# A change to a kernel

A Trainium2 kernel in raw Bass. Each change is traced through the code before it is run; then its result is given, and at the end why.

## The inputs

From the reference program:

~~~python
D_MODEL = 1024
BATCH = 1
SEQ = 512
DEPTH = 2
N_A_LAYERS = DEPTH // 2
N_B_LAYERS = DEPTH - N_A_LAYERS
PLE_DIM = 256
NORM_EPS = 1e-6
DN_HEADS = 8
DN_DK = 128
DN_DV = 128
DN_CONV = 4
DN_CHUNK = 64
DN_QK = DN_HEADS * DN_DK
DN_V = DN_HEADS * DN_DV
DN_IN = 2 * DN_QK + 2 * DN_V + 2 * DN_HEADS
DIL_CONFIGS = ((128, 1), (512, 4), (2048, 16))
N_ATT_GROUPS = len(DIL_CONFIGS)
HEAD_DIM = 128
Q_PER_GROUP = 4
KV_PER_GROUP = 2
Q_REP = Q_PER_GROUP // KV_PER_GROUP
ATT_BLOCK = 128
ALIBI_MAX = 8.0
Q_WIDTH = N_ATT_GROUPS * Q_PER_GROUP * HEAD_DIM
KV_WIDTH = N_ATT_GROUPS * 2 * KV_PER_GROUP * HEAD_DIM
ATT_OUT = Q_PER_GROUP * HEAD_DIM
MOE_GROUPS = 4
MOE_EXPERTS_PER_GROUP = 8
MOE_EXPERTS = MOE_GROUPS * MOE_EXPERTS_PER_GROUP
MOE_TOPK = 2
MOE_HIDDEN = 512
MOE_BLOCK = 128
kernel_name = 'yoco_deltanet_dilated_hmoe'
~~~

The reference program's inputs, by name, type and shape:

~~~text
x: float32 [1, 512, 1024]
p: float32 [2, 1, 512, 256]
a_norm: float32 [1, 1024]
a_w_in: float32 [1, 1024, 4112]
a_conv: float32 [1, 4, 3072]
a_A_log: float32 [1, 8]
a_dt_bias: float32 [1, 8]
a_o_norm: float32 [1, 128]
a_w_out: float32 [1, 1024, 1024]
kv_norm: float32 [1024]
w_kv: float32 [1024, 1536]
k_norm: float32 [3, 128]
b_norm: float32 [1, 1024]
b_w_q: float32 [1, 1024, 1536]
b_q_norm: float32 [1, 3, 128]
b_w_out: float32 [1, 512, 1024]
ffn_norm: float32 [2, 1024]
w_router_group: float32 [2, 1024, 4]
b_router_group: float32 [2, 4]
w_router_expert: float32 [2, 1024, 32]
b_router_expert: float32 [2, 32]
w1: float32 [2, 32, 1024, 512]
w3: float32 [2, 32, 1024, 512]
w2: float32 [2, 32, 512, 1024]
ple_norm: float32 [2, 1024]
w_ple_gate: float32 [2, 1024, 1024]
w_ple_proj: float32 [2, 256, 1024]
~~~

## The kernel

This version passes the check below. Parts that the changes do not touch are left out, as marked.

~~~python
from contextlib import ExitStack
import concourse.bass as bass
from concourse import mybir
import numpy as np
F32 = mybir.dt.float32
BF16 = mybir.dt.bfloat16
F32R = mybir.dt.float32r
I32 = mybir.dt.int32
ACT = mybir.ActivationFunctionType
ALU = mybir.AluOpType
AX = mybir.AxisListType
P = 128
D = 1024
SEQ = 512
NT = SEQ // P
DC = D // P
HALF = 512
EPS = 1e-6
PLE = 256
HEADS, DK = 8, 128
CONV = 4
QKV = 3 * HEADS * DK
GROUPS, QPG, KVPG, HD = 3, 4, 2, 128
# ... lines 24 to 33 left out
RING = 6
# ... lines 35 to 50 left out
class Ring:
    def __init__(self, buf, landed):
        self.buf, self.landed = buf, landed
        self.free, self.takes = [None] * RING, [0] * RING
    def load(self, sp, slot, dst, src):
        if self.free[slot]:
            sp.wait_ge(*self.free[slot])
        sp.dma_start(dst, src).then_inc(self.landed[slot], 16)
    def arrived(self, pe, slot, i=0):
        pe.wait_ge(self.landed[slot], (self.takes[slot] + 1 + i) * 16)
    def taken(self, slot, sem, value):
        self.takes[slot] += 1
        self.free[slot] = (sem, value)
    def flat(self, slot, n=4096):
        return self.buf[:, slot, 0:n]
# ... lines 66 to 77 left out
def slot_memory(k, slot):
    if slot < RING:
        return k.ring[:, slot, :]
    return k.ring2[:, slot - RING, :] if slot < RING + 2 else k.ring3[:, slot - RING - 2, :]
def pieces_in_slot(slot):
    return (PAIRS * PIECES - 1 - slot) // SLOTS_IN_RING + 1
def load_expert_pair(k, layer, pair, load):
    for m, w in enumerate((k.w1, k.w3, k.w2)):
        for half in range(2):
            load(2 * m + half, w[layer, half][bass.ds(pair, 1), :, :].rearrange("q p x -> (q p) x"))
def prefetch_experts(sp, k, layer, slots=range(RING)):
# ... lines 89 to 99 stand in the diff
        if piece == m:
            sp.dma_start(slot_memory(k, piece_slot(1, m)[0]), src).then_inc(k.landed_more[m], 16)
    sp.wait_ge(*dead)
    load_expert_pair(k, layer, 1, load)
def gate(k, layer, half):
    w = (k.ring3[:, 0, :], k.R.flat(GATE))[half].rearrange("p (c n) -> p c n", c=DC)
    return w, k.w_gate[layer].rearrange("(p c) n -> p c n", c=DC)[:, :, half * HALF:(half + 1) * HALF]
# ... lines 107 to 126 left out
def norm_scalar_rows(act, k, s, arrived=None, tiles=range(0, NT, 2)):
    for t in tiles:
        if arrived:
            act.wait_ge(*arrived[t])
# ... lines 131 to 145 left out
def norm_vector_rows(dve, k, s, arrived=None, tiles=range(1, NT, 2)):
    for t in tiles:
        if arrived:
            dve.wait_ge(*arrived[t])
# ... lines 150 to 153 left out
    dve.tensor_scalar(k.var[:, :], k.ss[:, :], 1.0 / D, EPS, ALU.mult, ALU.add).then_inc(s.var, 1)
# ... lines 155 to 164 left out
def variance(dve, k, s, by_scalar, by_vector):
    dve.wait_ge(s.ss_odd, by_vector)
    dve.wait_ge(s.ss, by_scalar)
    dve.tensor_scalar(k.var[:, :], k.ss[:, :], 1.0 / D, EPS, ALU.mult, ALU.add).then_inc(s.var, 1)
# ... lines 169 to 223 left out
def input_vector(dve, k, g):
    for a in range(NT // PAIR):
# ... lines 226 to 231 left out
        dve.tensor_scalar(k.var[:, t:t + PAIR], k.ss[:, t:t + PAIR], 1.0 / D, EPS, ALU.mult, ALU.add).then_inc(g.var, 1)
# ... lines 233 to 279 left out
def gates_pool(pool, k, g):
# ... lines 281 to 283 left out
    for j in range(1, PARTS):
        if j > 1:
            pool.wait_ge(g.folds, j - 1)
        pool.tensor_tensor(k.folded[:, :], first, k.ident[:, part_of(j)], ALU.add).then_inc(g.folds, 1)
# ... lines 288 to 347 left out
OUT_BANKS = (0, 1, 5, 6, 3, 4, 2, 7)
# ... lines 349 to 354 left out
def load_half_head(k, h, what):
    half = k.R.flat(what).rearrange("p (b x) -> p b x", b=2)[:, h % 2, :]
    return half, k.w_heads[h, what]
def delta_semaphores(k):
    s = Net()
# ... lines 360 to 372 stand in the diff
    return s
def invert_blocks(pool, k, s, g):
    part = slice(64 * g, 64 * (g + 1))
    L = k.Lb[part, :].rearrange("p (i j) -> p i j", i=BLOCK)
    T = k.Tb[part, :].rearrange("p (i j) -> p i j", i=BLOCK)
# ... lines 378 to 392 left out
def delta(k, loads, following):
    g = gate_semaphores(k)
    done, added = k.sem("dn_done"), k.sem("dn_added")
    s = delta_semaphores(k)
    R = k.R
    bank = k.bank
# ... lines 399 to 407 left out
    low, high = slice(0, P // 2), slice(P // 2, P)
    sides = ((slice(0, P), slice(0, P)), (low, high))
    with nc_block(k) as block:
        @block.tensor
        def _(pe):
            def queries_keys(h):
                pe.wait_ge(s.qk_landed[h % 2], 16 * (h // 2 + 1))
                w = load_half_head(k, h, 0)[0].rearrange("p (c j n) -> p c j n", c=DC, j=2)
                for j in range(2):
                    if h:
                        pe.wait_ge(s.conv, 2 * h - 1 + j)
                    for c in range(DC):
# ... lines 420 to 422 left out
                        if c == DC - 1:
                            m.then_inc(s.proj_qk, 1)
                        yield
            def values_gates(h):
                pe.wait_ge(s.vz_landed[h % 2], 16 * (h // 2 + 1))
                w = load_half_head(k, h, 1)[0].rearrange("p (c j n) -> p c j n", c=DC, j=2)
                for j in range(2):
# ... lines 430 to 433 left out
                    for c in range(DC):
                        m = pe.matmul(bank[j][:, :], w[:, c, j, :], k.xnT[:, c, :], start=(c == 0), stop=(c == DC - 1))
                        if c == DC - 1:
                            m.then_inc(s.proj_vz, 1)
# ... lines 438 to 446 stand in the diff
                pe.wait_ge(s.conv_v, HEADS)
                yield from unit(0, range(HEADS - 2))
                pe.wait_ge(s.sil_z, HEADS)
                yield from unit(1, range(HEADS - 2))
                pe.wait_ge(s.og, HEADS - 1)
                for u in range(2):
                    yield from unit(u, (HEADS - 2,))
                pe.wait_ge(s.Ts, HEADS)
                yield from unit(2, range(HEADS - 1))
                pe.wait_ge(s.nW, HEADS)
# ... lines 457 to 460 left out
            def keys(h, rest):
                q, kk = k.qk[:, h % 2, 0, :], k.qk[:, h % 2, 1, :]
                take(rest, DC)
                for j in range(2):
                    if h == 0 and j == 0:
                        pe.wait_ge(g.cb, 1)
                    pe.wait_ge(s.low, 2 * h + j + 1)
# ... lines 468 to 487 left out
            def squares_of(h):
                pe.wait_ge(s.olow, h + 1)
                wait(pe, s.ln_o, h)
                sum_of_squares(pe, k, bank[2], 0).then_inc(s.oss, 1)
            def recur(h, rest):
# ... lines 493 to 501 left out
                for l in range(JOINS):
# ... lines 503 to 511 left out
                    if l:
                        for t in range(NT):
                            last = pe.transpose(bank[5][low, t * P // 2:(t + 1) * P // 2], V[low, t, low], k.ident[low, low])
                        last.then_inc(s.Z, 1)
# ... lines 516 to 519 left out
                    if l:
                        pe.wait_ge(s.Ts, h + 1)
# ... lines 522 to 530 left out
                last.then_inc(s.W, 1)
                wait(pe, s.og, h)
                for t in range(NT):
                    last = pe.matmul(tile(bank[3], t), V[:, t, :], k.vb[:, t, :], start=True, stop=(t == 0),
                                     skip_group_check=True)
                    if t:
                        pe.wait_ge(s.nW, h + 1)
                        pe.wait_ge(s.St, 3 * h + t)
# ... lines 539 to 542 left out
                    pe.wait_ge(s.us, 4 * h + t + 1)
                    if t < NT - 1:
                        pe.matmul(tile(bank[4], t), k.kd[:, t, :], k.us[:, t, :], start=True,
                                  stop=True).then_inc(s.dS, 1)
# ... lines 547 to 569 left out
                recur(h, values_gates(h + 1))
            rest = early_units()
            recur(HEADS - 1, rest)
# ... lines 573 to 579 stand in the diff
            pe.wait_ge(s.og, HEADS)
            for u in range(2 * NT):
                for last in unit(u, (HEADS - 1,) if u <= EARLY else range(HEADS)):
                    pass
# ... lines 584 to 592 stand in the diff
                which, h = at
                tap = lambda n: k.conv_w[:, which, h * CONV + n:h * CONV + n + 1]
                dve.wait_ge(*arrived)
                dve.tensor_scalar(out, x[:, :], tap(CONV - 1), None, ALU.mult).then_inc(s.cstep, 1)
                for n in range(1, CONV):
                    dve.wait_ge(s.cstep, stepped + n)
                    ins = dve.scalar_tensor_tensor(out[:, n:], x[:, 0:SEQ - n], tap(CONV - 1 - n), out[:, n:],
                                                   ALU.mult, ALU.add)
# ... lines 601 to 609 left out
            def keys(h):
# ... lines 611 to 613 left out
                for j in range(2):
                    dve.wait_ge(s.sq, 2 * h + j + 1)
                    low_square(dve, k, k.sqr[:, j, :], j).then_inc(s.low, 1)
# ... lines 617 to 646 left out
            def low_output(h):
                dve.wait_ge(s.osq, h + 1)
                low_square(dve, k, k.osq[:, :], 0).then_inc(s.olow, 1)
            def tokens(h):
                wait(dve, s.X, JOINS * h)
                wait(dve, s.W, h)
                wait(dve, s.dS, 3 * h)
# ... lines 654 to 665 left out
            def outputs(h):
                dve.wait_ge(s.rn_o, h + 1)
                dve.scalar_tensor_tensor(k.og[:, :], bank[7][:, :], k.g_o[:, 0:1], k.rnorm[:, 2, :], ALU.mult,
                                         ALU.mult).then_inc(s.og_step, 1)
                dve.wait_ge(s.og_step, h + 1)
                dve.tensor_tensor(k.oT[:, h, :], k.og[:, :], k.vz[:, h % 2, 1, :], ALU.mult).then_inc(s.og, 1)
            def recur(h):
                T, V = k.T[:, h % 2, :, :], k.V[:, h % 2, :, :]
                for l in range(JOINS):
# ... lines 675 to 681 left out
                    else:
                        dve.wait_ge(s.Z, h + 1)
                        dve.tensor_copy(T[low, :, low], bank[5][low, 0:NT * P // 2].rearrange("p (t n) -> p t n", t=NT)).then_inc(
# ... lines 685 to 692 left out
                for t in range(NT - 1):
                    dve.wait_ge(s.dS, 3 * h + t + 1)
                    new, old = k.state[:, t % 2, :], k.state[:, (t - 1) % 2, :]
                    if t == 0:
                        dve.tensor_copy(new, tile(bank[4], 0)).then_inc(s.St, 1)
                    else:
                        dve.wait_ge(s.St, 3 * h + t)
                        dve.scalar_tensor_tensor(new, old, head_of(k.eGlast, h)[:, t:t + 1], tile(bank[4], t),
                                                 ALU.mult, ALU.add).then_inc(s.St, 1)
# ... lines 702 to 720 left out
            for u in range(2 * NT):
                dve.wait_ge(done, u + 1)
                out = k.H[:, u % NT, u // NT * HALF:(u // NT + 1) * HALF]
                dve.tensor_tensor(out, out, bank[OUT_BANKS[u]][:, :], ALU.add).then_inc(added, 1)
        @block.scalar
        def _(act):
# ... lines 727 to 737 left out
            def silu_vz(h):
                if h >= 2:
                    act.wait_ge(s.v_turned, h - 1)
                    act.wait_ge(s.og, h - 1)
                act.wait_ge(s.conv_v, h + 1)
                act.activation(k.vz[:, h % 2, 0, :], k.cv[:, 2, :], ACT.Silu).then_inc(s.sil_v, 1)
                act.wait_ge(s.proj_vz, 2 * h + 2)
                act.activation(k.vz[:, h % 2, 1, :], bank[1][:, :], ACT.Silu).then_inc(s.sil_z, 1)
# ... lines 746 to 764 left out
            def root(h):
                act.wait_ge(s.oss, h + 1)
                act.activation(k.rnorm[:, 2, :], bank[2][:, :], ACT.Ln, bias=k.eps[:, 0:1],
                               scale=1.0 / DK).then_inc(s.ln_o, 1)
                act.wait_ge(s.ln_o, h + 1)
                act.activation(k.rnorm[:, 2, :], k.rnorm[:, 2, :], ACT.Exp, scale=-0.5).then_inc(s.rn_o, 1)
            def recur(h):
                if h:
                    root(h - 1)
                act.wait_ge(s.W, h + 1)
                act.activation(k.nWT[:, :], bank[6][:, :], ACT.Copy, scale=-1.0).then_inc(s.nW, 1)
                for t in range(NT):
                    act.wait_ge(s.u, 4 * h + t + 1)
                    act.activation(k.us[:, t, :], tile(bank[3], t), ACT.Copy).then_inc(s.us, 1)
                act.wait_ge(s.o, h + 1)
                act.activation(k.sq_high[:, 0, :], bank[7][:, :], ACT.Square)
                act.activation(k.osq[:, :], bank[7][:, :], ACT.Square).then_inc(s.osq, 1)
# ... lines 782 to 794 left out
        def _(pool):
            gates_pool(pool, k, g)
            pool.memset(k.Tb[:, :], 0.0).then_inc(s.init, 1)
            pool.wait_ge(s.init, 1)
            pool.memset(k.Tb[:, 0:BLOCK * BLOCK:BLOCK + 1], 1.0).then_inc(s.init, 1)
# ... lines 800 to 802 left out
        def _(sp):
            per = P // BLOCK
            def weights(h, what):
                landed = (s.qk_landed, s.vz_landed)[what]
                if h >= 2:
                    sp.wait_ge((s.proj_qk, s.proj_vz)[what], 2 * (h - 1))
                dst, src = load_half_head(k, h, what)
                sp.dma_start(dst, src).then_inc(landed[h % 2], 16)
# ... lines 811 to 816 left out
            def gather(group):
                sp.wait_ge(s.exported, 16 * per * GROUP * (group + 1))
                sp.dma_start(k.Lb[64 * group:64 * (group + 1), :], k.L_blocks[group]).then_inc(s.blocks, 16)
            def scatter(group):
                sp.wait_ge(s.flipped, group + 1)
                for which, src in ((0, k.Tb), (1, k.Lb)):
                    for r in range(per):
# ... lines 824 to 827 left out
                        sp.dma_start(out, src[at:at + 16, :].rearrange("p (i j) -> p i j", i=BLOCK)).then_inc(s.returned, 16)
            def inverse(h):
                if h % GROUP == 0:
                    sp.wait_ge(s.returned, 16 * 2 * per * (h // GROUP + 1))
                if h >= 2:
                    sp.wait_ge(s.u, 4 * (h - 1))
# ... lines 834 to 843 stand in the diff
                for which in range(2):
                    sp.dma_start(k.inverses[which, h].rearrange("t i n -> i t n"),
                                 four(k.zeros[:, :])).then_inc(s.zeroed, 16)
            weights(2, 0)
            for h in range(HEADS - 1):
                export(h)
                if h + 3 < HEADS:
# ... lines 851 to 857 stand in the diff
            inverse(1)
            export(HEADS - 1)
            gather(1)
            for h in range(2, HEADS):
                weights(h, 1)
# ... lines 863 to 870 stand in the diff
    s = norm_semaphores(k, tag)
    (s.proj, s.sq, s.sums, s.ln, s.rn, s.out, s.scaled, s.vproj, s.v, s.xh, s.xh_odd, s.xq, s.low) = (
        k.sem(f"{tag}_{name}") for name in
        ("proj", "sq", "sums", "ln", "rn", "out", "scaled", "vproj", "v", "xh", "xh_odd", "xq", "low"))
    return s
def attend_semaphores(k):
    s = Net()
    (s.S, s.biased, s.peak, s.exp, s.inv, s.prob, s.turned, s.PTa, s.PTb, s.O, s.out, s.dist, s.w_out, s.done,
     s.added) = (
# ... lines 880 to 883 left out
def square(act, k, s, n, bank):
    act.wait_ge(s.proj, n + 1)
# ... lines 886 to 889 left out
def low_head(pool, k, s, n):
    pool.wait_ge(s.sq, n + 1)
    low_square(pool, k, k.sqr[:, n % 2, :], n % 2).then_inc(s.low, 1)
# ... lines 893 to 907 left out
        out, bank, rnorm = in_residues(out), residues(bank[:, :]), residues(rnorm)
    else:
        bank = bank[:, :]
    dve.scalar_tensor_tensor(out, bank, gain, rnorm, ALU.mult, ALU.mult).then_inc(s.out, 1)
class Keys:
    def __init__(self, k, s):
        self.k, self.s = k, s
        self.heads = GROUPS * KVPG
# ... lines 916 to 919 left out
    def tensor(self, pe):
        k, s, bank = self.k, self.s, self.k.bank
        def sums(j):
            pe.wait_ge(s.low, j + 1)
# ... lines 924 to 942 left out
        for j in range(KVPG):
            project(j, slice(AHEAD * P, SEQ)).then_inc(s.proj, 1)
        sums(0)
        for j in range(KVPG, self.heads):
# ... lines 947 to 950 left out
            project(j, slice(0, SEQ)).then_inc(s.proj, 1)
# ... lines 952 to 954 left out
        for n, (strided, d) in enumerate(self.units()):
# ... lines 956 to 967 left out
            last.then_inc(s.vproj, 1)
    def scalar(self, act):
        k, s, bank = self.k, self.s, self.k.bank
        act.activation(k.xn_last[:, HALF:], k.H[:, AHEAD, HALF:], ACT.Square, accum_out=k.ss[:, 0:1]).then_inc(s.ss, 1)
# ... lines 972 to 974 left out
        act.activation(k.xn_last[:, 0:HALF], k.H[:, AHEAD, 0:HALF], ACT.Copy, scale=k.rstd[:, AHEAD:NT]).then_inc(s.xn_odd, 1)
# ... lines 976 to 991 left out
    def vector(self, dve):
        k, s, bank = self.k, self.s, self.k.bank
        dve.wait_ge(s.ss, 1)
        dve.tensor_tensor(k.ss[:, AHEAD:NT], k.ss[:, AHEAD:NT], k.ss[:, 0:1], ALU.add).then_inc(s.ss_odd, 1)
        dve.wait_ge(s.ss_odd, 1)
        dve.tensor_scalar(k.var[:, AHEAD:NT], k.ss[:, AHEAD:NT], 1.0 / D, EPS, ALU.mult, ALU.add).then_inc(s.var, 1)
# ... lines 998 to 1000 left out
        dve.tensor_scalar(k.xn_last[:, HALF:], k.H[:, AHEAD, HALF:], k.rstd[:, AHEAD:NT], None, ALU.mult).then_inc(s.xn, 1)
        dve.wait_ge(s.turned, 1)
        low = bank[6][:, :].rearrange("p (c n) -> p c n", c=4)
        dve.tensor_tensor(k.xnT[:, 0:4, AHEAD * P:], low, bcast(k.g_kv[:, 0:4], 2, P), ALU.mult).then_inc(s.xnT, 1)
        dve.tensor_copy(k.xhT[:, 0:4, AHEAD * P:], low).then_inc(s.xh, 1)
# ... lines 1006 to 1008 left out
        for n, (strided, d) in enumerate(self.units()):
            dve.wait_ge(s.vproj, n + 1)
# ... lines 1011 to 1015 left out
def attention(k, preceding, load_out, following):
    kv, q, s = feature_semaphores(k, "kf"), feature_semaphores(k, "qf"), attend_semaphores(k)
    keys = Keys(k, kv)
    bank, R = k.bank, k.R
    blocks = [(qh, d) for qh in range(QPG) for d in range(4)]
# ... lines 1021 to 1027 stand in the diff
    def gain_of(n):
        return k.g_kq[:, 1, n % GROUPS:n % GROUPS + 1]
    def head_of_query(n):
        return n % GROUPS * QPG + n // GROUPS
    def place(u):
        return u // 2, u % 2
    with nc_block(k) as block:
        @block.tensor
        def _(pe):
            def sums(n):
                pe.wait_ge(q.low, n + 1)
                wait(pe, q.ln, n)
                sum_of_squares(pe, k, bank[SUMS], n % 2).then_inc(q.sums, 1)
            def project(n, chunks):
# ... lines 1042 to 1048 left out
                for c in chunks:
                    if n == 0:
                        pe.wait_ge(kv.xq, c + 1)
                    if n == 2 and c == 0:
                        pe.wait_ge(kv.v, 2 * NT)
                    last = pe.matmul(bank_of(n)[:, :], w[:, c, :], k.xhT[:, c, :], start=(c == 0), stop=(c == DC - 1))
                    if c == DC - 1:
                        last.then_inc(q.proj, 1)
                    if n and c == 3:
# ... lines 1058 to 1064 stand in the diff
                    if c == last:
                        ins.then_inc(s.done, 1)
            def scores(b):
                qh, d = blocks[b]
                head, tokens = qh // 2, slice(d * P, (d + 1) * P)
                pe.wait_ge(q.out, GROUPS * (qh + 1))
                wait(pe, s.biased, 2 * b)
                pe.matmul(bank[FULL][:, :], k.qT[:, qh, tokens], k.kT[:, head, :], start=True, stop=True)
                for g in (1, 2):
                    last = pe.matmul(bank[NEAR][:, (g - 1) * P:g * P], k.qT[:, g * QPG + qh, tokens],
# ... lines 1075 to 1082 left out
            def combine(b):
                qh, d = blocks[b]
                head = qh // 2
# ... lines 1086 to 1088 left out
                for n in range(6):
                    v = k.V[:, 0, n] if n < 4 else k.V[:, n - 3, d]
                    weights = k.PTa[:, n * P:(n + 1) * P] if n < 4 else k.PTb[:, (n - 4) * P:(n - 3) * P]
                    last = pe.matmul(bank[OUT][:, 0:P], v[:, head * HD:(head + 1) * HD], weights, start=(n == 0),
# ... lines 1093 to 1095 left out
            for g in range(GROUPS):
                R.takes[3 + g] += 1
            s.dist_landed = (R.landed[5], (R.takes[5] + 1) * 16)
            pe.wait_ge(kv.out, keys.heads)
# ... lines 1100 to 1113 stand in the diff
                        pe.wait_ge(s.out, HALVES)
                    if unit >= 2:
                        pe.wait_ge(s.added, unit - 1)
                    output(bank[unit % 2], unit, (0, 1), 0, 1)
                if b >= 0:
                    combine(b)
                if head < LAST:
                    project(head, range(DC // 2, DC))
                if b + 2 < NB:
                    scores(b + 2)
            pe.wait_ge(s.biased, 2 * NB)
            for u in range(3):
                output(bank[FINAL[u]], u, (2,), 2, 3)
# ... lines 1127 to 1139 stand in the diff
                scaled_head(dve, k, q, n, k.qT[:, head_of_query(n), :], bank_of(n), gain_of(n), True)
            def biased(b):
                qh, d = blocks[b]
# ... lines 1143 to 1146 left out
                dve.scalar_tensor_tensor(sc[:, 0:SEQ], k.dist[:, 3 - d:3 - d + SEQ], -slope(0, qh),
                                         bank[FULL][:, :], ALU.mult, ALU.add)
                for g in (1, 2):
# ... lines 1150 to 1152 left out
                    last.then_inc(s.biased, 1)
            def peak(b):
                dve.wait_ge(s.biased, 2 * b + 2)
# ... lines 1156 to 1161 left out
                dve.tensor_scalar(k.sc[:, b % 2, :], k.sc[:, b % 2, :], k.inv[:, b % 2:b % 2 + 1], None,
                                  ALU.mult).then_inc(s.prob, 1)
            def add(out_bank, u, times):
# ... lines 1165 to 1171 stand in the diff
            dve.tensor_scalar(k.g_kq[:, 1, :], k.g_kq[:, 1, :], HD ** -0.5, None, ALU.mult).then_inc(q.scaled, 1)
            dve.wait_ge(q.scaled, 1)
            for n in range(2):
                scaled(n)
            dve.wait_ge(*s.dist_landed)
            for b in range(-2, NB):
                if 0 <= b + 1 < NB:
                    biased(b + 1)
# ... lines 1180 to 1182 left out
                    dve.tensor_copy(k.PTb[:, :], bank[TURNED_NEAR][:, 0:2 * P]).then_inc(s.PTb, 1)
                if 0 <= b + 1 < NB:
                    peak(b + 1)
# ... lines 1186 to 1195 stand in the diff
                act.wait_ge(s.peak, b + 1)
                sc = k.sc[:, b % 2, :]
# ... lines 1198 to 1221 left out
        def _(pool):
            for n in range(keys.heads):
                low_head(pool, k, kv, n)
            for n in range(LAST):
                low_head(pool, k, q, n)
        @block.sync
# ... lines 1228 to 1234 stand in the diff
    (s.stored, s.tokens, s.logits, s.gdiff, s.gexp, s.ediff, s.eexp, s.chosen, s.ranks, s.most, s.steps, s.places,
     s.parts, s.extra, s.sums, s.cleared, s.both, s.even, s.odd, s.blank, s.p, s.product, s.kept) = (
# ... lines 1237 to 1300 left out
def route_vector(dve, k, s, layer):
# ... lines 1302 to 1346 left out
    dve.tensor_tensor(k.M[:, :, :], k.oh1[:, :, :], k.oh2[:, :, :], ALU.add).then_inc(s.chosen, 1)
# ... lines 1348 to 1352 left out
def route_pool(pool, k, s):
    pool.memset(k.by_expert[32:ODD, :], 0.0).then_inc(s.cleared, 1)
    pool.wait_ge(s.cleared, 1)
    pool.tensor_tensor(k.both[:, :], k.ident[:, 0:LOGITS], k.ident[:, ODD:ODD + LOGITS], ALU.add).then_inc(s.both, 1)
# ... lines 1357 to 1391 left out
     s.spread, s.added, s.fetching) = (
# ... lines 1393 to 1397 left out
def build_slots(dve, k, s, pair, i, alone=False):
# ... lines 1399 to 1403 left out
    dve.tensor_tensor(
        k.slot1h[:, :, :].rearrange("p t (e n) -> p t e n", e=2), bcast(ranks, 3, SLOTS),
        bcast(bcast(k.iota, 1, 2), 1, NT), ALU.is_equal).then_inc(s.slots, 1)
    dve.wait_ge(s.slots, i + 1)
    dve.tensor_scalar(ranks, ranks, float(SLOTS), None, ALU.subtract).then_inc(s.shift, 1)
def identify_tokens(pe, k, s, pair, i, alone=False):
    pe.wait_ge(s.slots, i + 1)
# ... lines 1411 to 1423 left out
def place_slots(dve, k, s, pair, i, alone=False):
    dve.wait_ge(s.ids, i + 1)
    held = k.held[:, bass.ds(pair, 1)]
    dve.tensor_reduce(held, k.bank[4][:, 0:2], AX.X, ALU.add).then_inc(s.held, 1)
# ... lines 1428 to 1430 left out
    dve.tensor_scalar(k.index[:, :], held, float(ABSENT), None, ALU.add).then_inc(s.index, 1)
# ... lines 1432 to 1437 left out
def fetch_rows(pool, k, s, layer, i, alone=False):
# ... lines 1439 to 1474 left out
def split_results(dve, k, s, i):
    for n in range(2):
        high, low = parts_of(k, n)
        dve.wait_ge(s.high, 2 * i + n + 1)
        dve.scalar_tensor_tensor(low, k.bank[2 + n][:, :], k.weight_now[:, 0:1], high, ALU.mult,
                                 ALU.subtract).then_inc(s.low, 1)
def add_results(dve, k, s, i, js):
    for j in js:
# ... lines 1483 to 1485 left out
        dve.tensor_tensor(out, out, k.bank[6 + j % 2][:, :], ALU.add).then_inc(s.added, 1)
def add_last(dve, k, s, i):
    for m in range(2 * NT):
# ... lines 1489 to 1491 left out
        dve.tensor_tensor(out, out, k.bank[m % 4][:, :], ALU.add).then_inc(s.added, 1)
def spread_last(pe, k, s, i):
    pe.wait_ge(s.Sb, i + 1)
    for m in range(2 * NT):
        t, n = m // 2, m % 2
        if m < 2:
            pe.wait_ge(s.low, 2 * i + n + 1)
        if m >= 4:
            pe.wait_ge(s.added, 8 * i + m - 3)
# ... lines 1501 to 1503 left out
def spread(pe, k, s, i, js, alone=False):
    for j in js:
        n, t = j // NT, j % NT
        if j == js[0]:
            pe.wait_ge(s.Sb, i + 1)
            pe.wait_ge(s.low, 2 * i + n + 1)
        if not alone or j >= 2:
            wait(pe, s.added, 8 * i + j - 1)
# ... lines 1512 to 1514 left out
def expert_up(pe, k, m, half, memory, out, done, arrived):
# ... lines 1516 to 1523 left out
    last.then_inc(done, 1)
# ... lines 1525 to 1529 left out
def expert_down(pe, k, s, i, memory, arrived, alone=False):
    pe.wait_ge(s.hT, i + 1)
    if not alone:
        wait(pe, s.low, 2 * i)
# ... lines 1534 to 1548 left out
    before = (lambda sem, value: None) if alone else (lambda sem, value: wait(act, sem, value))
# ... lines 1550 to 1563 left out
def experts_tensor(pe, k, s, r, layer):
    R = k.R
    landed = landed_counts(k, layer)
    def pair(j, q, first=False, last=False):
        i = TURN * j + q
        memory = lambda m: slot_memory(k, piece_slot(q, m)[0])
        def arrived(m):
            slot, time = piece_slot(q, m)
            sem, base = landed[slot]
            pe.wait_ge(sem, j * (16 * TURN * PIECES // SLOTS_IN_RING) + (base + 16 * (time + 1)))
# ... lines 1574 to 1618 left out
        R.free[slot] = ended(s, SLOTS_IN_RING * (pieces_in_slot(slot) - 1) + slot)
# ... lines 1620 to 1667 left out
def experts_loads(sp, k, s, r, layer):
    landed = [sem for sem, _ in landed_counts(k, layer)]
    def load_of(j, q, pieces=range(PIECES)):
        def load(m, src):
            if m not in pieces:
                return
            slot = piece_slot(q, m)[0]
            n = PIECES * q + m
            if j is not None and n >= SLOTS_IN_RING:
                sem, count = ended(s, n - SLOTS_IN_RING)
                sp.wait_ge(sem, j * (TURN * (2 if sem is s.yps else 1)) + count)
            elif j is not None:
                sem, count = ended(s, TURN * PIECES + n - SLOTS_IN_RING)
                sp.wait_ge(sem, (j - 1) * (TURN * (2 if sem is s.yps else 1)) + count)
            elif n >= SLOTS_IN_RING:
                sp.wait_ge(*ended(s, n - SLOTS_IN_RING))
            sp.dma_start(slot_memory(k, slot), src).then_inc(landed[slot], 16)
# ... lines 1685 to 1698 left out
def more_semaphores(k, layer):
    s = expert_semaphores(k, f"my{layer}")
    s.landed, s.done, s.reloaded = (k.sem(f"my{layer}_{name}") for name in ("landed", "done", "reloaded"))
    return s
def more_experts(eng, k, s, r, layer, body, first=None, then=None):
    eng.wait_ge(r.extra, 1)
    extra = eng.value_load(k.extra[0:1, layer:layer + 1], min_val=0, max_val=SEQ // SLOTS - 1)
    with eng.If(extra > 0):
        if first:
            first()
        with eng.Fori(0, extra) as p:
            with eng.Fori(0, PAIRS) as pair:
                i = p * PAIRS + pair
                eng.wait_ge(s.done, i + 1)
                body(i, pair)
        if then:
            eng.wait_ge(s.done, extra * PAIRS + 1)
            then()
def more_tensor(pe, k, s, i, pair):
# ... lines 1718 to 1721 left out
    pe.wait_ge(s.landed, (i + 1) * (16 * RING))
# ... lines 1723 to 1730 left out
    spread(pe, k, s, i, range(NT), alone=True)
    spread(pe, k, s, i, range(NT, 2 * NT), alone=True)
def more_vector(dve, k, s, layer, i, pair):
# ... lines 1734 to 1743 left out
    dve.wait_ge(s.added, 8 * i + 8)
    dve.sem_inc(s.done, 1)
# ... lines 1746 to 1766 left out
def ahead_scalar(act, k, s, a, j):
# ... lines 1768 to 1779 left out
    if j == 2 * AHEAD:
        act.wait_ge(s.sum, j + 1)
        act.activation(k.product[:, 0, :], k.H[:, AHEAD, 0:HALF], ACT.Square, accum_out=k.ss[:, AHEAD:NT]).then_inc(a.ss, 1)
# ... lines 1783 to 1787 left out
def ahead_vector(dve, k, s, a, j):
    if j == 2 * AHEAD - 1:
        dve.wait_ge(a.ss, AHEAD)
        dve.tensor_scalar(k.var[:, 0:AHEAD], k.ss[:, 0:AHEAD], 1.0 / D, EPS, ALU.mult, ALU.add).then_inc(a.var, 1)
# ... lines 1792 to 1803 left out
    R = k.R
# ... lines 1805 to 1841 left out
def embed_vector(dve, k, s, r, a, layer):
# ... lines 1843 to 1845 left out
    for j in range(2 * NT):
# ... lines 1847 to 1852 left out
        dve.tensor_tensor(out, out, k.sg[:, j % 2, :], ALU.add).then_inc(s.sum, 1)
        if a:
            ahead_vector(dve, k, s, a, j)
def feed_forward(k, layer, following):
# ... lines 1857 to 1864 left out
    with nc_block(k) as block:
        @block.tensor
        def _(pe):
# ... lines 1868 to 1873 left out
            pe.wait_ge(s.added, 8 * (PAIRS - 1))
# ... lines 1875 to 1881 left out
        def _(dve):
            route_vector(dve, k, r, layer)
            experts_vector(dve, k, s, r, layer)
            dve.wait_ge(s.added, 8 * PAIRS)
            dve.sem_inc(m.done, 1)
# ... lines 1887 to 1911 left out
        def _(sp):
            def more(slot, src):
# ... lines 1914 to 1920 stand in the diff
                sp.dma_start(dst, src).then_inc(e.p, 16)
            sp.wait_ge(*ended(s, PAIRS * PIECES - 8))
            sp.dma_start(*gate(k, layer, 0)).then_inc(e.gates, 16)
            sp.wait_ge(*ended(s, (PAIRS - 1) * PIECES + GATE))
            sp.dma_start(*gate(k, layer, 1)).then_inc(k.R.landed[GATE], 16)
            more_experts(sp, k, m, r, layer, lambda i, pair: load_expert_pair(k, layer, pair, more),
                         first=lambda: sp.wait_ge(*s.gate_landed),
                         then=lambda: sp.dma_start(*gate(k, layer, 1)).then_inc(m.reloaded, 16))
            if following:
# ... lines 1930 to 1937 left out
def host_distances():
    j = np.arange(P)
    dist = (4 * j[:, None] - np.arange(-3, SEQ)[None, :]).astype(np.float32)
# ... lines 1941 to 1968 left out
def build(nc, t, out):
    with ExitStack() as ctx:
# ... lines 1971 to 1973 left out
        def sb(name, shape, dt=F32):
            names.append(name)
            return scope[-1].enter_context(nc.sbuf_tensor(f"{name}_{len(names)}", shape, dt))
# ... lines 1977 to 1982 left out
        k.bank = [ctx.enter_context(nc.psum_tensor(f"bank{i}", [P, HALF], F32)) for i in range(8)]
# ... lines 1984 to 1988 left out
        k.ring2 = sb("ring2", [P, 2, 4096])
# ... lines 1990 to 2020 left out
        k.R = Ring(k.ring, [k.sem(f"landed{i}") for i in range(RING)])
# ... lines 2022 to 2033 left out
        with phase():
# ... lines 2035 to 2065 left out
            def loads(sp, g, weights):
# ... lines 2067 to 2072 left out
                for dst, src in early:
                    sp.dma_start(dst, src).then_inc(g.early, 16)
                weights(1, 0)
                for dst, src in late:
                    sp.dma_start(dst, src).then_inc(g.late, 16)
# ... lines 2078 to 2082 left out
            k.kt, k.L, k.A = (k.R.flat(slot).rearrange("p (h t n) -> p h t n", h=HEADS, t=NT) for slot in (2, 4, 5))
            k.qg = k.R.flat(3).rearrange("p (h n) -> p h n", h=HEADS)
            k.oT = k.ring2[:, 1, :].rearrange("p (h n) -> p h n", h=HEADS)
            k.vz = sb("vz", [P, 2, 2, SEQ])
            k.by_gate = k.vz[:, 0, 0, :]
            k.folded = sb("folded", [P, 2 * HEADS])
            k.sq_high, k.sq_low = (sb(name, [P, 2, SEQ], F32R) for name in ("sq_high", "sq_low"))
            k.rnorm = sb("rnorm", [P, 3, SEQ])
# ... lines 2091 to 2096 stand in the diff
            part = lambda at, n: by_head[:, at * SEQ:(at + n) * SEQ]
            four = lambda a: a.rearrange("p (t n) -> p t n", t=NT)
            k.qk = part(0, 4).rearrange("p (b j n) -> p b j n", b=2, j=2)
            k.sqr = part(4, 2).rearrange("p (j n) -> p j n", j=2)
            k.cv = by_head[:, 6 * SEQ:9 * SEQ].rearrange("p (j n) -> p j n", j=3)
            k.dif, k.glogB = (four(part(at, 1)) for at in (9, 10))
            k.eGrow = k.rnorm[:, 2, :]
            k.C = part(4, 2).rearrange("p (l t n) -> p l t n", l=JOINS, t=NT)
# ... lines 2105 to 2111 stand in the diff
                prefetch_experts(sp, k, 0, (0,))
            delta(k, loads, prefetch_first)
            end_phase()
        def group(w, slot, g):
            return (k.R.flat(slot).rearrange("p (c n) -> p c n", c=DC),
                    w.rearrange("(p c) n -> p c n", c=DC)[:, :, g * HALF:(g + 1) * HALF])
        def load_kv(sp):
            for g in range(GROUPS):
                k.R.load(sp, 3 + g, *group(t["w_kv"], 3 + g, g))
            for g in range(1, GROUPS):
                k.R.load(sp, g, *group(t["b_w_q"][0], g, g))
        def load_first_query(sp):
            sp.dma_start(*group(t["b_w_q"][0], 0, 0)).then_inc(k.R.landed[0], 16)
        for layer in range(2):
# ... lines 2126 to 2162 left out
            with phase():
                k.kT = k.ring3[:, 0, 0:3072].rearrange("p (h n) -> p h n", h=GROUPS * KVPG)
                k.V = k.ring3[:, 1, 0:3072].rearrange("p (g t n) -> p g t n", g=GROUPS, t=NT)
                k.qT = sb("qT", [P, GROUPS * QPG, SEQ])
                k.sqr = k.ring3[:, 0, 3072:].rearrange("p (j n) -> p j n", j=2)
                k.rnorm = k.ring3[:, 1, 3072:].rearrange("p (j n) -> p j n", j=2)
                k.PTb = sb("PTb", [P, 2 * P])
                k.sq_high, k.sq_low = (sb(name, [P, 2, SEQ], F32R) for name in ("sq_high", "sq_low"))
                (k.peak, k.total, k.inv) = (
# ... lines 2172 to 2187 stand in the diff
                attention(k, load_first_query, load_out, prefetch)
            end_phase()
_INS = ["x", "kv_norm", "w_kv", "b_norm", "b_w_q", "b_w_out", "a_norm", "a_A_log", "a_dt_bias", "a_o_norm",
        "a_w_out", "ffn_norm", "w1", "w3", "w2", "ple_norm", "w_ple_gate", "w_ple_proj"]
def kernel(**inputs):
# ... lines 2193 to 2203 left out
    heads = w_in[:, :4 * HEADS * DK].reshape(P, DC, 4, HEADS, DK)
# ... lines 2205 to 2226 left out
~~~

## The check

Each version is built for the chip and then run in the instruction-level simulator with its race detector on. The run must end, and the outputs must be finite and agree with the reference within bounds. A version can fail by a data race, a semaphore race, a deadlock, NaN or inf, wrong values, a read of memory that it has not written, or a refusal by the build. The simulator fills memory that was never written with NaN and refuses most reads of bytes that still belong to an earlier tile. The race detector takes semaphore waits and drains, with what follows from them, as order. Queue order serves between TensorE's matmuls and transposes, except in the row-tile case below; on another engine it does not order a compute instruction's write after an earlier compute instruction's read, whatever the distance. It also counts as data races, when nothing orders them, two engines on one PSUM bank and 32-partition quadrant, reads included; two matmuls from different row tiles of one tiling mode into one bank and quadrant; and two Pool instructions in which different Q7 cores both read or both write the same 16 partitions, the cores being counted from each operand's start partition. A wait on an engine's compute instruction covers its earlier compute instructions. Most reads of SBUF or PSUM bytes last written under another tensor's name are refused, padding included.

## Change 1, to the kernel above

~~~diff
--- before.py
+++ after.py
@@ -89,11 +89,6 @@
     def load(m, src):
         if m in slots:
             k.R.load(sp, m, slot_memory(k, m), src)
-    load_expert_pair(k, layer, 0, load)
-def load_at_start(sp, k, layer, m):
-    def load(piece, src):
-        if piece == m:
-            sp.dma_start(slot_memory(k, m), src).then_inc(k.R.landed[m], 16)
     load_expert_pair(k, layer, 0, load)
 def prefetch_second(sp, k, layer, m, dead):
     def load(piece, src):
@@ -360,13 +355,13 @@
     (s.proj_qk, s.proj_vz, s.conv, s.conv_v, s.cstep, s.sil, s.sil_v, s.sil_z, s.sq, s.ssq, s.grow, s.gB,
      s.clip, s.ln, s.rn, s.qkn, s.grams, s.turned, s.dec, s.eg, s.kt, s.L, s.A, s.qg, s.vstep, s.zeroed,
      s.exported, s.blocks, s.init, s.inv, s.flipped, s.returned, s.C, s.tok, s.v_turned, s.X, s.Xs, s.Y, s.Vs,
-     s.Z, s.Ts, s.W, s.nW, s.u, s.us, s.dS, s.St, s.o, s.osq, s.oss, s.ln_o, s.rn_o, s.og_step, s.og, s.low, s.olow) = (
+     s.Z, s.Ts, s.W, s.nW, s.u, s.us, s.dS, s.St, s.o, s.osq, s.oss, s.ln_o, s.rn_o, s.og_step, s.og, s.low, s.olow, s.w_late) = (
          k.sem(f"dn_{name}") for name in
             ("proj_qk", "proj_vz", "conv", "conv_v", "cstep", "sil", "sil_v", "sil_z", "sq", "ssq", "grow",
              "gB", "clip", "ln", "rn", "qkn", "grams", "turned", "dec", "eg", "kt", "L", "A", "qg", "vstep",
              "zeroed", "exported", "blocks", "init", "inv", "flipped", "returned", "C", "tok", "v_turned",
              "X", "Xs", "Y", "Vs", "Z", "Ts", "W", "nW", "u", "us", "dS", "St", "o", "osq", "oss", "ln_o",
-             "rn_o", "og_step", "og", "low", "olow"))
+             "rn_o", "og_step", "og", "low", "olow", "w_late"))
     s.qk_landed = [k.sem(f"dn_qk_landed{i}") for i in range(2)]
     s.vz_landed = [k.sem(f"dn_vz_landed{i}") for i in range(2)]
     s.inverse = [k.sem(f"dn_inverse{i}") for i in range(2)]
@@ -438,9 +433,9 @@
                         yield
             def unit(u, chunks):
                 n, t = u // NT, u % NT
-                w = R.flat(n).rearrange("p (h n) -> p h n", h=HEADS)
                 for c in chunks:
-                    yield pe.matmul(bank[OUT_BANKS[u]][:, :], k.oT[:, c, t * P:(t + 1) * P], w[:, c, :],
+                    w = k.w_out_late[c] if n else R.flat(0)[:, c * HALF:(c + 1) * HALF]
+                    yield pe.matmul(bank[OUT_BANKS[u]][:, :], k.oT[:, c, t * P:(t + 1) * P], w,
                                     start=(c == 0), stop=(c == HEADS - 1), skip_group_check=True)
             def early_units():
                 R.arrived(pe, 0)
@@ -573,7 +568,7 @@
             for _ in rest:
                 pass
             squares_of(HEADS - 1)
-            R.arrived(pe, 1)
+            pe.wait_ge(s.w_late, 16 * HEADS)
             pe.wait_ge(s.us, NT * HEADS)
             for _ in unit(4, range(HEADS - 1)):
                 pass
@@ -584,9 +579,8 @@
                 last.then_inc(done, 1)
             R.free[2], R.free[4] = (s.tok, 3 * HEADS), (s.C, JOINS * HEADS)
             R.free[3] = R.free[5] = (s.o, HEADS)
-            for n in range(2):
-                R.takes[n] += 1
-                R.free[n] = (done, NT * (n + 1))
+            R.takes[0] += 1
+            R.free[0], R.free[1] = (done, NT), (s.proj_vz, 2 * HEADS)
         @block.vector
         def _(dve):
             def conv(x, out, at, arrived, stepped, finished):
@@ -834,10 +828,13 @@
                 for which, dst in ((0, k.T), (1, k.V)):
                     sp.dma_start(dst[:, h % 2, :, :], k.inverses[which, h].rearrange("t i n -> i t n")).then_inc(
                         s.inverse[h % 2], 16)
-            def w_out(n):
-                sp.wait_ge(*((s.proj_qk, 2 * HEADS) if n == 0 else (s.proj_vz, 2 * HEADS)))
-                sp.dma_start(R.flat(n).rearrange("p (h n) -> p h n", h=HEADS),
-                             k.w_out[:, :, n * HALF:(n + 1) * HALF]).then_inc(R.landed[n], 16)
+            def w_out_first():
+                sp.wait_ge(s.proj_qk, 2 * HEADS)
+                sp.dma_start(R.flat(0).rearrange("p (h n) -> p h n", h=HEADS),
+                             k.w_out[:, :, 0:HALF]).then_inc(R.landed[0], 16)
+            def w_out_late(heads):
+                for h in heads:
+                    sp.dma_start(k.w_out_late[h], k.w_out[:, h, HALF:]).then_inc(s.w_late, 16)
             loads(sp, g, weights)
             sp.wait_ge(s.zeroed, 1)
             for h in range(HEADS):
@@ -851,7 +848,7 @@
                     weights(h + 3, 0)
                 if h == GROUP - 1:
                     gather(0)
-            w_out(0)
+            w_out_first()
             sp.wait_ge(s.zeroed, 1 + 16 * 2 * HEADS)
             scatter(0)
             inverse(0)
@@ -863,8 +860,8 @@
                 if h == GROUP:
                     scatter(1)
                 inverse(h)
-            w_out(1)
-            following(sp, (s.og, HEADS))
+            w_out_late(range(6))
+            following(sp, (s.og, HEADS), lambda: w_out_late(range(6, HEADS)), (s.og, HEADS - 1))
 NSCORE = SEQ + 2 * P
 NDIST = 3 + SEQ + 2 * P
 def feature_semaphores(k, tag):
@@ -1021,7 +1018,8 @@
     NB, LAST = len(blocks), GROUPS * QPG
     SUMS, FULL, NEAR, TURNED, TURNED_NEAR, OUT = 2, 3, 4, 5, 6, 7
     FINAL = (SUMS, FULL, NEAR, 0, 1, TURNED, TURNED_NEAR, OUT)
-    HALVES = NB // 2
+    HALVES, BEGUN = NB // 2, NB // 2 + 1
+    EARLY_UNITS = NB - BEGUN
     slope = lambda g, qh: 2.0 ** (-8.0 * (g * QPG + qh + 1) / (GROUPS * QPG))
     def bank_of(n):
         return bank[(0, 1, OUT)[n]] if n < 3 else bank[(n - 3) % 2]
@@ -1058,7 +1056,7 @@
                         sums(n - 1)
             def output(out, u, chunks, first, last):
                 t, n = place(u)
-                w = R.flat(3).rearrange("p (h n) -> p h n", h=QPG)
+                w = k.w_out_b
                 for c in chunks:
                     ins = pe.matmul(out[:, :], k.aoT[:, c, t * P:(t + 1) * P], w[:, c, n * HALF:(n + 1) * HALF],
                                     start=(c == first), stop=(c == last), skip_group_check=True)
@@ -1100,14 +1098,14 @@
             for n in range(3):
                 project(n, range(DC))
             for b in range(-2, NB):
-                head, unit = b + 5, b - HALVES
+                head, unit = b + 5, b - BEGUN
                 if b >= 0:
                     turn(b)
                 if head < LAST:
                     project(head, range(DC // 2))
                 elif head == LAST:
                     sums(LAST - 1)
-                else:
+                elif unit >= 0:
                     if unit == 0:
                         pe.wait_ge(s.w_out, 16)
                         pe.wait_ge(q.out, LAST)
@@ -1127,13 +1125,16 @@
             pe.wait_ge(s.out, NB)
             for u in range(2 * NT):
                 if u in (3, 4):
-                    pe.wait_ge(s.added, 2 * NT - 4 + u)
-                output(bank[FINAL[u]], u, (3,) if u < 3 else (2, 3), 2, 3)
+                    pe.wait_ge(s.added, EARLY_UNITS - 4 + u)
+                if u < EARLY_UNITS:
+                    output(bank[FINAL[u]], u, (3,) if u < 3 else (2, 3), 2, 3)
+                else:
+                    output(bank[FINAL[u]], u, range(QPG), 0, 3)
             for g in range(GROUPS):
                 R.takes[g] += 1
                 R.free[g] = (q.proj, LAST)
             R.takes[5] += 1
-            R.free[3], R.free[4], R.free[5] = (s.done, 4 * NT), (kv.vproj, 2 * NT), (s.biased, 2 * NB)
+            R.free[3], R.free[4], R.free[5] = (kv.vproj, 2 * NT), (kv.vproj, 2 * NT), (s.biased, 2 * NB)
         @block.vector
         def _(dve):
             def scaled(n):
@@ -1165,7 +1166,7 @@
                 t, n = place(u)
                 out = k.H[:, t, n * HALF:(n + 1) * HALF]
                 dve.wait_ge(s.done, times)
-                if times > 2 * NT:
+                if EARLY_UNITS < times <= 2 * EARLY_UNITS:
                     dve.wait_ge(s.added, u + 1)
                 dve.tensor_tensor(out, out, out_bank[:, :], ALU.add).then_inc(s.added, 1)
             keys.vector(dve)
@@ -1186,10 +1187,10 @@
                     normalise(b + 1)
                 if b + 4 < LAST:
                     scaled(b + 4)
-                if b >= HALVES:
-                    add(bank[(b - HALVES) % 2], b - HALVES, b - HALVES + 1)
+                if b >= BEGUN:
+                    add(bank[(b - BEGUN) % 2], b - BEGUN, b - BEGUN + 1)
             for u in range(2 * NT):
-                add(bank[FINAL[u]], u, 2 * NT + u + 1)
+                add(bank[FINAL[u]], u, EARLY_UNITS + u + 1)
         @block.scalar
         def _(act):
             def exps(b):
@@ -1228,7 +1229,7 @@
         def _(sp):
             preceding(sp)
             sp.wait_ge(kv.vproj, 2 * NT)
-            load_out(sp, s.w_out, R.landed[5])
+            load_out(sp, s.w_out, R.landed[5], (q.proj, LAST))
             following(sp, (s.biased, 2 * NB), (s.out, NB))
 def route_semaphores(k, layer):
     s = norm_semaphores(k, f"rt{layer}")
@@ -1914,7 +1915,6 @@
                 sp.dma_start(slot_memory(k, slot), src).then_inc(m.landed, 16)
             for dst, src in embedded(k, layer, 0):
                 sp.dma_start(dst, src).then_inc(r.p, 16)
-            load_at_start(sp, k, layer, 1 if layer == 0 else 3)
             experts_loads(sp, k, s, r, layer)
             sp.wait_ge(*ended(s, PAIRS * PIECES - 7))
             for dst, src in embedded(k, layer, 1):
@@ -2091,6 +2091,10 @@
             (k.T, k.V) = (shared[:, at:at + 1024].rearrange("p (b t n) -> p b t n", b=2, t=NT) for at in (5632, 6656))
             k.zeros = k.T[:, 0, :, :].rearrange("p t n -> p (t n)")
             (k.Lb, k.Tb) = (sb(name, [P, BLOCK * BLOCK]) for name in ("Lb", "Tb"))
+            spare = sb("spare", [P, 2 * HALF])
+            k.w_out_late = ([spare[:, n * HALF:(n + 1) * HALF] for n in range(2)]
+                            + [a[:, n * HALF:(n + 1) * HALF] for a in (k.Lb, k.Tb) for n in range(2)]
+                            + [k.vz[:, 0, n, :] for n in range(2)])
             k.step = shared[:, 7680:7680 + BLOCK * BLOCK // 4]
             k.state = shared[:, 7936:8192].rearrange("p (b n) -> p b n", b=2)
             by_head = shared[:, 0:11 * SEQ]
@@ -2105,7 +2109,10 @@
             k.kb, k.kd, k.vb, k.us = (four(part(at, 1)) for at in (9, 10, 1, 2))
             k.X = part(0, 1)[:, 0:NT * P // 2]
             k.nWT, k.osq, k.og = (part(at, 1) for at in (3, 6, 7))
-            def prefetch_first(sp, dead):
+            def prefetch_first(sp, dead, load_last, spent):
+                prefetch_experts(sp, k, 0, (1,))
+                sp.wait_ge(*spent)
+                load_last()
                 prefetch_experts(sp, k, 0, (2, 3, 4, 5))
                 for m in (2, 3):
                     prefetch_second(sp, k, 0, m, dead)
@@ -2172,16 +2179,18 @@
                     sb(name, [P, 2]) for name in
                     ("peak", "total", "inv"))
                 k.dist = k.R.flat(5, NDIST)
+                k.w_out_b = k.ring2[:, 1, :].rearrange("p (h n) -> p h n", h=QPG)
                 k.xn_last = k.ring3[:, 0, 3072:]
                 k.aoT = k.ring2[:, 0, 0:QPG * SEQ].rearrange("p (h n) -> p h n", h=QPG)
                 k.PTa = k.ring2[:, 0, 4096 - SEQ:]
                 k.sc = k.ring2[:, 0, QPG * SEQ:QPG * SEQ + 2 * NSCORE].rearrange("p (b n) -> p b n", b=2)
-                def load_out(sp, w_out, dist):
+                def load_out(sp, w_out, dist, projected):
                     sp.dma_start(k.dist, t["dist"]).then_inc(dist, 16)
-                    sp.dma_start(k.R.flat(3).rearrange("p (h n) -> p h n", h=QPG),
-                                 t["b_w_out"][0].rearrange("(h p) n -> p h n", p=P)).then_inc(w_out, 16)
+                    prefetch_experts(sp, k, 1, (3, 4))
+                    sp.wait_ge(*projected)
+                    sp.dma_start(k.w_out_b, t["b_w_out"][0].rearrange("(h p) n -> p h n", p=P)).then_inc(w_out, 16)
                 def prefetch(sp, no_keys, no_values):
-                    for slots in ((4,), (0, 1, 2), (5,)):
+                    for slots in ((0, 1, 2), (5,)):
                         prefetch_experts(sp, k, 1, slots)
                     prefetch_second(sp, k, 1, 2, no_keys)
                     prefetch_second(sp, k, 1, 3, no_values)
~~~

### Trace

1. The diff in order.
 - `load_at_start` is deleted. It loaded piece 1 (layer 0) or 3 (layer 1) at the start of `feed_forward`.
 - `s.w_late` is added in `delta_semaphores`.
 - `unit` takes its weights for n=1 from `k.w_out_late[c]`.
 - The wait `R.arrived(pe, 1)` becomes `pe.wait_ge(s.w_late, 16 * HEADS)`.
 - Slot 1 loses its take, and its free mark becomes `(s.proj_vz, 2 * HEADS)`.
 - `w_out` splits into `w_out_first` and `w_out_late`; `following` gains a callback and `(s.og, 7)`.
 - Attention: early units start at `BEGUN` = 9 instead of 8, so `EARLY_UNITS` = 7. `w_out_b` moves to ring2[:, 1]. The final waits, chunk ranges, free marks and `add` guards change.
 - `load_out` gets `(q.proj, LAST)` and prefetches slots 3 and 4.
 - The build gets `spare` and the `w_out_late` list; `prefetch_first` and `prefetch` change.

2. Removed `load_at_start`: does each expert slot still get its first piece? Layer 0: slot 0 by the kept `prefetch_experts(sp, k, 0, (0,))`, slot 1 by the new `(1,)`, slots 2 to 5 as before. Layer 1: 3 and 4 in `load_out`, 0 to 2 and 5 in `prefetch`. All six are covered once per layer.

3. Slot 1 count. Before, `w_out(1)` raised `R.landed[1]` and a take followed. Now neither happens, so landed and takes still agree. The new load waits `(s.proj_vz, 16)`. The last matmuls over that slot are head 7's `values_gates`, whose c = 7 matmul gives the 16th increment. The slot is dead by then.

4. `w_out_late` memory. `per` blocks for 64 partitions of four heads and four tiles give per = 4, BLOCK = 32, so `Lb` and `Tb` hold 1024 floats: two halves of 512 each. Six pieces go to `spare`, `Lb` and `Tb` before `following`. Could a scatter DMA still read `Lb`/`Tb`? `scatter(1)` is issued at h = GROUP, and `inverse(4)` then waits `s.returned` for `16 * 2 * per * 2`, the full total. The writes come after heads 4 to 7, so both are drained, and scatter itself waited `s.flipped`.

5. Pieces 6 and 7 go to `vz[:, 0, 0]` and `vz[:, 0, 1]`. The last head in half 0 is 6. SP waits `s.og` >= 7; the seventh increment sits on the multiply reading `vz[:, 0, 1]` for head 6. Is the transpose of `vz[:, 0, 0]` for head 6 also past? That og follows `rn_o`, which follows `oss` from `squares_of(6)`, on TensorE after head 6's value work; matmuls complete in program order, as the Trainium skill's TensorE page states. Head 7 writes half 1. The tensor name stays `vz`, so no foreign-name read arises.

6. Does the late load deadlock? TensorE waits `s.w_late` >= 128 after `squares_of(7)`. SP first needs `proj_vz` 16 and `og` 7. Both come before that: the printed early units wait `og` 7 themselves, and units 0 to 3 use slot 0 only. Eight DMAs on one semaphore with a wait for the full 128 is exact. Operands are F32 slices of [128, 512], legal as the moving operand.

7. `spare` adds 4 KiB per partition to the delta phase. Many `sb` lines are left out, so the total cannot be formed.

8. Attention loads. SP waits `kv.vproj` 8, loads `dist`, then slots 3 and 4, both freed by `(kv.vproj, 8)`, then waits `q.proj` 12. Head = b + 5, so head 11 finishes at b = 6. Unit 0 waits `s.w_out` at b = 9; no cycle. The owner of ring2[:, 1] before is not printed; the `q.proj` and `vproj` waits cover readers in both projections.

9. Early units. b = 9 gives unit 0, b = 15 gives unit 6. Banks are `unit % 2`: units 0, 2, 4, 6 on bank 0 and 1, 3, 5 on bank 1. At unit 2 the wait is `added` >= 1 and at unit 6 `added` >= 5; each covers the previous user of the same bank (unit 4 is the fifth add). DVE: `add(bank[(b - BEGUN) % 2], ...)` at b = 15 waits `done` 7 and reads bank 0, giving `added` 7.

10. Final units. FINAL = (2, 3, 4, 0, 1, 5, 6, 7). At u = 3 the bank is 0 and the wait is `EARLY_UNITS - 4 + u` = 6. At u = 4 the bank is 1 and the wait is 7. With eight units the old numbers were 7 and 8, matching unit 6 on bank 0 and unit 7 on bank 1. With seven units the last on bank 0 is unit 6, whose read raises `added` to 7, and the last on bank 1 is unit 5, value 6. Is u = 3 therefore allowed before unit 6 is read? A value of 6 says only units 0 to 5 were added. The `output(bank[0], 3, (2, 3), 2, 3)` matmul starts with `start=True` over bank 0.

11. Does another wait order it? Before u = 3 TensorE waits `s.biased` 32 and `s.out` 16, and runs u = 0 to 2 without a wait on `added`. DVE issues its `biased` work and the b = 15 `PTb` copy before add 6, and after add 6 only further adds, which signal nothing but `added`. `combine(15)` needs `PTb`, which precedes add 6, so `s.out` 16 need not follow add 6. The scalar lines for `s.out` are partly left out, but no printed line ties them to `added`. `output` is printed whole and has no wait. The read of bank 0 by DVE and the TensorE write are unordered.

12. The remaining guard: `EARLY_UNITS < times <= 14` covers final u = 0 to 6 (times 8 to 14), each waiting the first add of that `H` half. u = 7 runs all four chunks on bank 7 and has no earlier add. These agree.

13. Weighing: the delta moves close with waits. The riskiest new access is u = 3's matmul into bank 0, whose wait is one short since seven units shift the bank parity. The Trainium skill's PSUM page says a TensorE write and a VectorE read on one bank and quadrant collide, and the checker counts the missing order whatever the timing. The forecast is a data race on bank 0 in attention.

Verdict before the run: it fails with a data race (chance of passing: 6 in 100).

### Result

The version failed with a data race.

~~~text
PsumBankConflict: PSUM bank conflict (core 0): PE WRITE(bank0) and the earlier DVE READ(bank0) both use PSUM bank 0, partitions 0-31, and nothing orders them: the earlier instruction is DVE instruction #942 and engine PE is only synchronized with DVE instructions through #941.
Prior Instruction I-7264 : DVE TensorTensor wait:S[at_done]>=7 out=[dt.float32@H_2_set+3072:[[4096, 128], [1, 512]]] in=[dt.float32@H_2_set+3072:[[4096, 128], [1, 512]], dt.float32@bank0_set:[[512, 128], [1, 512]]] op=AluOpType.add  update:S[at_added]++1
Current Instruction I-6949 :  PE Matmult wait:S[at_added]>=6 out=[dt.float32@bank0_set:[[512, 128], [1, 512]]] in=[dt.float32@ring2_3_set+6656:[[8192, 128], [1, 512]], dt.float32@ring2_3_set+1152:[[8192, 128], [1, 128]]] start_tensor_calc=True stop_tensor_calc=False tile_size=(128, 128) tile_position=(0, 0) 
~~~

## Trying a fix

Steps 10 and 11 found it: PE I-6949 is final unit 3 into bank0 after `at_added` >= 6, while DVE I-7264 (#942), waiting `at_done` >= 7, reads unit 6's result and raises `at_added` to 7. One wait for `EARLY_UNITS` before final unit 3 must cover both reused banks.

~~~diff
--- before.py
+++ after.py
@@ -1125,6 +1125,6 @@
             pe.wait_ge(s.out, NB)
             for u in range(2 * NT):
-                if u in (3, 4):
-                    pe.wait_ge(s.added, EARLY_UNITS - 4 + u)
+                if u == 3:
+                    pe.wait_ge(s.added, EARLY_UNITS)
                 if u < EARLY_UNITS:
                     output(bank[FINAL[u]], u, (3,) if u < 3 else (2, 3), 2, 3)
~~~

The seventh add is the last read of bank 0 and follows the sixth, the last of bank 1, so one wait for 7 orders both writes. Its `done` 7 comes from b = 15, before the wait, so no cycle arises. Later adds follow the seventh on the same engine and are harmless. No memory or count changes. What remains is a fault hidden later, in the layer 1 expert loads or slot counts, which the trace found consistent. Chance of passing: 90 in 100.

The patched version passed the check.

The run confirms that final unit 3 now follows the seventh add, and that the late loads, slots and memory pass in the simulator; the patched version was not run on a chip. The patch cures the fault. It gives up only final unit 3's overlap with unit 6's add and keeps the whole change. Unit 4 already waited for 7 and is still behind that value by queue order. No other printed place needs mending.

## Why change 1 failed

The deciding rule is on the PSUM page of the Trainium skill: a TensorE write and a VectorE read of one bank and quadrant at once collide with wrong data. Before the change there were eight early units, and `2 * NT - 4 + u` gave 7 at u = 3 and 8 at u = 4, the adds of the last units on banks 0 and 1. Without the order a chip can hit the collision, or lose unit 6's sum before it is read (not run).

The trace in hindsight. The forecast was right and for the real cause; steps 10 and 11 decided it.

Step 8 says that the owner of `ring2[:, 1]` before is not printed. What holds it in attention just before `w_out_b` stands in left-out lines, so the step's next claim, that the `q.proj` and `vproj` waits cover its readers, had no printed support.

Step 5's "TensorE after head 6's value work" and step 11's point on `s.out` rest partly on left-out lines. Step 7 left the growth open. The build accepted the failing version, with `spare` in it, and the patched version, which differs from it in one guard, settles in the simulator the doubts on the late loads and the slots.

To carry over. When a change alters how many units rotate over PSUM banks, recompute for each bank which unit used it last. Before the bank's next matmul, TensorE must be ordered after that unit's add, by a wait for at least its count or by another wait that implies it. With two banks, an odd number of units in place of an even one swaps which bank was used last.
